# A change to a kernel

A Trainium2 kernel in Tile for eight cores. Each change is traced through the code before it is run; then its result is given, and at the end why.

## The inputs

From the reference program:

~~~python
D_MODEL = 1024
BATCH = 1
SEQ = 256
DEPTH = 2
EPS = 1e-6
D_FF = 4 * D_MODEL
CONV_CH = D_MODEL // 2
CONV_WIDTH = 31
ATTN_HEAD_DIM = 64
ATTN_HEADS = (D_MODEL // 2) // ATTN_HEAD_DIM
ATTN_WIDTH = ATTN_HEADS * ATTN_HEAD_DIM
MOBA_BLOCK = 256
MOBA_TOP_K = 3
MOBA_Q_CHUNK = 32
AB_IN_WIDTH = 2 * CONV_CH + 3 * ATTN_WIDTH
AB_OUT_WIDTH = CONV_CH + ATTN_WIDTH
LRU_WIDTH = D_MODEL
LRU_HEADS = 8
LRU_BLOCK = LRU_WIDTH // LRU_HEADS
LRU_CONV_WIDTH = 4
LRU_C = 8.0
N_EVEN = (DEPTH + 1) // 2
N_ODD = DEPTH // 2
kernel_name = "hybrid_conformer_moba_rglru_block"
_drawn_inputs = setup_float32
def setup_float32(seed: int = 0) -> dict:
    key = jax.random.key(0)
    ks = iter(jax.random.split(key, 32))
    f32 = jnp.float32
    def nrm(shape, fan_in):
        return jax.random.normal(next(ks), shape, f32) * (fan_in ** -0.5)
    def gain(shape):
        return 1.0 + 0.02 * jax.random.normal(next(ks), shape, f32)
    def bias(shape):
        return 0.01 * jax.random.normal(next(ks), shape, f32)
    x = jax.random.normal(next(ks), (BATCH, SEQ, D_MODEL), f32)
    a_c = jax.random.uniform(next(ks), (N_ODD, LRU_WIDTH), f32, 0.9, 0.999)
    a_base = a_c ** (1.0 / LRU_C)
    lam = jnp.log(a_base) - jnp.log1p(-a_base)
    return {
        "x": x,
        "mix_norm": gain((DEPTH, D_MODEL)),
        "mlp_norm": gain((DEPTH, D_MODEL)),
        "w_up": nrm((DEPTH, D_MODEL, D_FF), D_MODEL),
        "w_down": nrm((DEPTH, D_FF, D_MODEL), D_FF),
        "ab_w_in": nrm((N_EVEN, D_MODEL, AB_IN_WIDTH), D_MODEL),
        "ab_conv_w": nrm((N_EVEN, CONV_WIDTH, CONV_CH), CONV_WIDTH),
        "ab_ln_g": gain((N_EVEN, CONV_CH)),
        "ab_ln_b": bias((N_EVEN, CONV_CH)),
        "ab_w_out": nrm((N_EVEN, AB_OUT_WIDTH, D_MODEL), AB_OUT_WIDTH),
        "c_w_in": nrm((N_ODD, D_MODEL, 2 * LRU_WIDTH), D_MODEL),
        "c_conv_w": nrm((N_ODD, LRU_CONV_WIDTH, LRU_WIDTH), LRU_CONV_WIDTH),
        "c_conv_b": bias((N_ODD, LRU_WIDTH)),
        "c_w_r": nrm((N_ODD, LRU_HEADS, LRU_BLOCK, LRU_BLOCK), LRU_BLOCK),
        "c_b_r": bias((N_ODD, LRU_HEADS, LRU_BLOCK)),
        "c_w_i": nrm((N_ODD, LRU_HEADS, LRU_BLOCK, LRU_BLOCK), LRU_BLOCK),
        "c_b_i": bias((N_ODD, LRU_HEADS, LRU_BLOCK)),
        "c_lambda": lam,
        "c_w_out": nrm((N_ODD, LRU_WIDTH, D_MODEL), LRU_WIDTH),
        "final_norm": gain((D_MODEL,)),
    }
def setup_float32(seed=0):
    import zlib
    import numpy as np
    out = dict(_drawn_inputs(seed))
    spreads = {}
    factors = {'mix_norm': 2.85,
     'ab_ln_g': 14.1,
     'ab_ln_b': 27.884,
     'c_conv_b': 23.405,
     'c_b_r': 64.0,
     'c_b_i': 81.824,
     'final_norm': 23.476,
     'mlp_norm': 5.207}
    for name, (base, spread) in spreads.items():
        noise = np.random.default_rng([zlib.crc32(name.encode()), seed]).standard_normal(out[name].shape)
        drawn = base * np.exp(spread * noise) if base else spread * noise
        out[name] = __import__('jax').numpy.asarray(drawn.astype(out[name].dtype))
    for name, factor in factors.items():
        out[name] = (out[name] * factor).astype(out[name].dtype)
    return out
def setup_inputs():
    return {k: jnp.asarray(v).astype(jnp.bfloat16) for k, v in setup_float32(0).items()}
~~~

## The kernel

This version passes the check below. Lines that stand in the diff are not repeated here, as marked.

~~~python
from concourse import mybir
import concourse.bass as bass
from concourse.masks import make_identity
AF = mybir.ActivationFunctionType
OP = mybir.AluOpType
AX = mybir.AxisListType
BF = mybir.dt.bfloat16
F32 = mybir.dt.float32
MESH = ("core_a", "core_b", "hbm")
GROUPS = [list(range(8))]
EPS = 1e-6
LOG_SET = "natural_log_exp_and_others"
def input_shard_spec():
    return {
        "w_up": (None, None, MESH),
        "w_down": (None, MESH, None),
        "ab_conv_w": (None, None, MESH),
        "ab_w_out": (None, None, "hbm"),
        "c_w_out": (None, None, "hbm"),
        "c_conv_w": (None, None, MESH),
        "c_conv_b": (None, MESH),
        "c_w_r": (None, MESH, None, None),
        "c_b_r": (None, MESH, None),
        "c_w_i": (None, MESH, None, None),
        "c_b_i": (None, MESH, None),
        "c_lambda": (None, MESH),
    }
def kernel(tc, ins, outs):
    with tc.sbuf_pool(name="sb", bufs=1) as sb, tc.psum_pool(name="ps", bufs=1) as psp:
        with tc.manual_schedule():
            body(tc, ins, outs, sb, psp)
def body(tc, ins, outs, sb, psp):
# ... lines 33 to 42 stand in the diff
        return psp.tile(shape, dt, name=name, tag="bank%d" % b)
# ... lines 44 to 60 stand in the diff
    xo = st([64, 512], BF, "xo")
    nc.sync.dma_start(out=xo[:], in_=ins["x"][0, bass.ds((pid // 2) * 64, 64), bass.ds(half * 512, 512)])
    wo0 = st([128, 8, 512], BF, "wo0")
    for h in (1, 0):
        for q in range(2):
            nc.sync.dma_start(
                out=wo0[:, 4 * h + 2 * q : 4 * h + 2 * q + 2, :],
                in_=ins["ab_w_out"][0, 512 * h : 512 * h + 512, :].rearrange("(p b) c -> p b c", b=4)[:, 2 * q : 2 * q + 2, :],
            )
    prC = st([8, 128], BF, "prC")
    nc.sync.dma_start(out=prC[0:4, :], in_=ins["c_conv_w"][0])
    for r, nm in ((4, "c_conv_b"), (7, "c_lambda")):
        nc.sync.dma_start(out=prC[r : r + 1, :], in_=ins[nm][:, :])
    for r, nm in ((5, "c_b_r"), (6, "c_b_i")):
        nc.sync.dma_start(out=prC[r : r + 1, :], in_=ins[nm][:, 0, :])
    wup = [st([128, 8, 512], BF, "wup%d" % i) for i in range(2)]
    wdn = [st([128, 4, 1024], BF, "wdn%d" % i) for i in range(2)]
    cwi = st([128, 8, 2, 128], BF, "cwi")
    wri = st([128, 2, 128], BF, "wri")
    wo1 = st([128, 8, 512], BF, "wo1")
    gf = st([128, 256], BF, "gf")
    gate_n = [0]
    def gate(t):
        P.memset(t, 0.0)
    def load_up(i, k0):
        nc.sync.dma_start(out=wup[i][:, k0 : k0 + 2, :], in_=ins["w_up"][i, 128 * k0 : 128 * k0 + 256, :].rearrange("(k p) c -> p k c", p=128))
    def load_dn(i, f):
        nc.sync.dma_start(out=wdn[i][:, f, :], in_=ins["w_down"][i, 128 * f : 128 * f + 128, :])
    def load_cwi():
        csrc = ins["c_w_in"][0].rearrange("(k p) (g c) -> p k g c", p=128, g=2)
        for g in (1, 0):
            for q in range(2):
                nc.sync.dma_start(out=cwi[:, 4 * q : 4 * q + 4, g, :], in_=csrc[:, 4 * q : 4 * q + 4, g, bass.ds(pid * 128, 128)])
        nc.sync.dma_start(out=wri[:, 0, :], in_=ins["c_w_r"][0, 0])
        nc.sync.dma_start(out=wri[:, 1, :], in_=ins["c_w_i"][0, 0])
    def load_wo1():
        for q in range(4):
            nc.sync.dma_start(out=wo1[:, 2 * q : 2 * q + 2, :], in_=ins["c_w_out"][0, 256 * q : 256 * q + 256, :].rearrange("(r p) c -> p r c", p=128))
    def load_gf():
        for q in range(4):
            nc.sync.dma_start(
# ... lines 102 to 109 stand in the diff
    yar = st([128, 4, 64], BF, "yar")
    xg = [st([128, 4, 64], BF, "xg%d" % i) for i in range(2)]
    hx = [[st([128, 8, 2, 64], BF, "hx%d_%d" % (i, p)) for p in range(2)] for i in range(2)]
    dn = [[st([128, 8, 2, 32], BF, "dn%d_%d" % (i, p)) for p in range(4)] for i in range(2)]
    dr = [[st([128, 8, 2, 32], BF, "dr%d_%d" % (i, p)) for p in range(4)] for i in range(2)]
    x2b = st([128, 8, 32], BF, "x2b")
    cx = st([128, 4, 8, 2, 32], BF, "cx")
    r2 = st([128, 32], F32, "r2")
    rb2 = st([128, 8, 32], F32, "rb2")
# ... lines 119 to 126 stand in the diff
        def send(dst, src, pat, kind="rearrange", **kw):
            send_to(dst[:], sem_of[id(dst)], src, pat, kind, **kw)
        def send_to(dst, s, src, pat, kind="rearrange", **kw):
            inc = cc.remote_dma_broadcast_einops(dst, src, remote_sem=s, **{kind: pat}, **kw)
            cc.wait_inc(s, inc, acquire=[dst])
        idb = st([128, 128], BF, "idb")
        make_identity(nc, idb[:])
        onesb = st([128, 128], BF, "onesb")
        V.memset(onesb[:], 1.0)
        wrm = st([128, 512], BF, "wrm")
        V.memset(wrm[:], 0.0)
        pwm = bank([128, 512], F32, 7, "pwm")
# ... lines 139 to 215 stand in the diff
            id2[:].unsqueeze(1).broadcast_to([128, 16, 64]),
            prBT[:, 0:16].unsqueeze(2).broadcast_to([128, 16, 64]),
            op=OP.mult,
# ... lines 219 to 227 stand in the diff
        rbx = st([128, 256], F32, "rbx")
        S.copy(rbx[:], prb[:])
        pqk = bank([128, 256], F32, 4, "pqk")
        for k in range(8):
            T.matmul(pqk[:], win[:, k, 2:4, :], xt[:, k, :], start=(k == 0), stop=(k == 7))
        psc = bank([128, 384], F32, 5, "psc")
        gt = st([64, 256], F32, "gt")
        V.tensor_tensor(gt[:], pvg[64:128, :], rbx[64:128, :], op=OP.mult)
        S.activation(gt[:], gt[:], AF.Tanh, scale=0.5)
        vt = st([64, 256], F32, "vt")
# ... lines 238 to 245 stand in the diff
        T.matmul(psc[:, 128:384], idb[:], bias[:, 128:384], start=False, stop=False, skip_group_check=True)
        pv = bank([128, 2, 64], F32, 2, "pv")
        for i in range(2):
            for k in range(8):
                T.matmul(pv[:, i, :], xt[:, k, 128 * i : 128 * i + 128], win[:, k, 4, :], start=(k == 0), stop=(k == 7))
# ... lines 251 to 265 stand in the diff
        pe = st([128, 384], BF, "pe")
        sl = (slice(0, 128), slice(128, 384))
# ... lines 268 to 347 stand in the diff
                k, c, p = ks[n]
                T.matmul(
                    pz[f][:],
                    wup[i][:, k, 128 * f : 128 * f + 128],
                    hx[i][p][:, c::2, k % 2, :],
                    start=(n == 0),
                    stop=(n == 7),
                )
# ... lines 356 to 524 stand in the diff
            V.tensor_copy(
# ... lines 526 to 569 stand in the diff
~~~

## The check

Each version is built for the chip and then run in the instruction-level simulator with its race detector on. The run must end, and the outputs must be finite and agree with the reference within bounds. A version can fail by a data race, a semaphore race, a deadlock, NaN or inf, wrong values, a read of memory that it has not written, or a refusal by the build. The simulator fills memory that was never written with NaN and refuses most reads of bytes that still belong to an earlier tile. Tile gives a tile its slot at its first write; tiles of one tag take their slots in the order in which the code first writes them, while other ready work may be reordered; a deadlock over slots is found when the kernel is built. The race detector takes semaphore waits and drains, with what follows from them, as order. Queue order serves between TensorE's matmuls and transposes, except in the row-tile case below; on another engine it does not order a compute instruction's write after an earlier compute instruction's read, whatever the distance. It also counts as data races, when nothing orders them, two engines on one PSUM bank and 32-partition quadrant, reads included; two matmuls from different row tiles of one tiling mode into one bank and quadrant; and two Pool instructions in which different Q7 cores both read or both write the same 16 partitions, the cores being counted from each operand's start partition. A wait on an engine's compute instruction covers its earlier compute instructions. Most reads of SBUF or PSUM bytes last written under another tensor's name are refused, padding included.

## Change 1, to the kernel above

~~~diff
--- before.py
+++ after.py
@@ -33,10 +33,6 @@
     nc = tc.nc
     V, S, P, T = nc.vector, nc.scalar, nc.gpsimd, nc.tensor
     out = outs[0]
-    pid = nc.sync.partition_id()
-    half = pid % 2
-    pidv = nc.vector.partition_id()
-    halfv = pidv % 2
     def st(shape, dt, name):
         return sb.tile(shape, dt, name=name)
     def bank(shape, dt, b, name):
@@ -44,17 +40,22 @@
     xs = st([128, 2, 1024], BF, "xs")
     nc.sync.dma_start(out=xs[:, 0, :], in_=ins["x"][0, 0:128, :])
     nc.scalar.dma_start(out=xs[:, 1, :], in_=ins["x"][0, 128:256, :])
+    S.preload_act_table_set("exp_and_others")
     prA = st([16, 128], BF, "prA")
-    nc.sync.dma_start(out=prA[:], in_=ins["mix_norm"][:, :].rearrange("a (k p) -> (a k) p", p=128))
+    nc.scalar.dma_start(out=prA[:], in_=ins["mix_norm"][:, :].rearrange("a (k p) -> (a k) p", p=128))
     prB = st([32, 128], BF, "prB")
     V.memset(prB[:], 0.0)
     nc.scalar.dma_start(out=prB[0:15, :], in_=ins["ab_conv_w"][0, 0:30, :].rearrange("(j two) c -> j (two c)", two=2))
     nc.scalar.dma_start(out=prB[15:16, 0:64], in_=ins["ab_conv_w"][0, 30:31, :])
+    pid = nc.sync.partition_id()
+    half = pid % 2
+    pidv = nc.vector.partition_id()
+    halfv = pidv % 2
     win = st([128, 8, 5, 64], BF, "win")
     wsrc = ins["ab_w_in"][0].rearrange("(k p) (g c) -> p k g c", p=128, g=5)
     for g in (1, 0, 2, 3, 4):
         nc.sync.dma_start(out=win[:, :, g, :], in_=wsrc[:, :, g, bass.ds(pid * 64, 64)])
-    nc.scalar.dma_start(out=prB[16:32, :], in_=ins["mlp_norm"][:, :].rearrange("a (k p) -> (a k) p", p=128))
+    nc.sync.dma_start(out=prB[16:32, :], in_=ins["mlp_norm"][:, :].rearrange("a (k p) -> (a k) p", p=128))
     lnp = st([128, 2, 4], BF, "lnp")
     nc.sync.dma_start(out=lnp[:, 0, :], in_=ins["ab_ln_g"][0].rearrange("(p b) -> p b", b=4))
     nc.sync.dma_start(out=lnp[:, 1, :], in_=ins["ab_ln_b"][0].rearrange("(p b) -> p b", b=4))
@@ -102,8 +103,6 @@
                 out=gf[32 * q : 32 * q + 32, :],
                 in_=ins["final_norm"][256 * q : 256 * q + 256].partition_broadcast(32),
             )
-    load_up(0, 0)
-    load_up(0, 2)
     zc = st([64, 4, 2, 64], BF, "zc")
     ya = st([64, 4, 2, 64], BF, "ya")
     zcr = st([128, 4, 64], BF, "zcr")
@@ -119,8 +118,8 @@
     yc = st([128, 4, 2, 64], BF, "yc")
     ycr = st([128, 8, 64], BF, "ycr")
     fo = st([128, 256], BF, "fo")
-    fr = st([128, 8, 256], BF, "fr")
-    shared = [zcr, yar, *hx[0], *hx[1], *dr[0], *dr[1], rb2, ycr, fr, cx]
+    fr = [st([64, 8, 256], BF, "fr%d" % h) for h in range(2)]
+    shared = [zcr, yar, *hx[0], *hx[1], *dr[0], *dr[1], rb2, ycr, *fr, cx]
     with tc.collective(replica_groups=GROUPS, shared_outs=[t[:] for t in shared], sems=len(shared) + 3) as cc:
         sem_of = {id(t): s for t, s in zip(shared, cc.sems)}
         cx_sems = cc.sems[len(shared) - 1 :]
@@ -139,77 +138,78 @@
         def warm(n, cols=256):
             for _ in range(n):
                 T.matmul(pwm[:, 0:cols], onesb[:], wrm[:, 0:cols], start=True, stop=True)
-        onesf = st([128, 128], F32, "onesf")
-        V.memset(onesf[:], 1.0)
-        onel = st([128, 128], BF, "onel")
-        V.memset(onel[:], 1.0 / 512)
         epst = st([128, 1], F32, "epst")
         V.memset(epst[:], EPS)
         nhalf = st([128, 2], F32, "nhalf")
         V.memset(nhalf[:], -0.5)
+        quart = st([128, 1], F32, "quart")
+        V.memset(quart[:], 0.25)
         stab = st([128, 8], F32, "stab")
         for h in range(8):
             V.memset(stab[:, h : h + 1], 2.0 ** -(h + 1))
-        z2 = st([128, 288], BF, "z2")
-        V.memset(z2[:], 0.0)
-        xp = st([128, 260], BF, "xp")
-        V.memset(xp[:], 0.0)
         slope = st([128, 1], F32, "slope")
         V.tensor_copy(slope[:], stab[:, bass.ds(pidv, 1)])
-        dist = st([128, 384], F32, "dist")
-        P.iota(dist[:, 0:128], [[1, 128]], base=0, channel_multiplier=-1, allow_small_or_imprecise_dtypes=True)
-        P.iota(dist[:, 128:384], [[1, 256]], base=-128, channel_multiplier=-1, allow_small_or_imprecise_dtypes=True)
-        warm(10)
         idf = st([128, 128], F32, "idf")
         V.tensor_copy(idf[:], idb[:])
         id2 = st([128, 64], F32, "id2")
         V.tensor_scalar(id2[0:64, :], idf[0:64, 0:64], 0.5, None, op0=OP.mult)
         V.tensor_scalar(id2[64:128, :], idf[64:128, 64:128], 0.5, None, op0=OP.mult)
+        dist = st([128, 384], F32, "dist")
+        P.iota(dist[:, 0:128], [[1, 128]], base=0, channel_multiplier=-1, allow_small_or_imprecise_dtypes=True)
+        P.iota(dist[:, 128:384], [[1, 256]], base=-128, channel_multiplier=-1, allow_small_or_imprecise_dtypes=True)
         bias0 = st([128, 384], BF, "bias0")
         V.tensor_scalar(bias0[:], dist[:], slope[:], None, op0=OP.mult)
         bias = st([128, 384], BF, "bias")
         P.affine_select(bias[:, 0:128], bias0[:, 0:128], [[-1, 128]], OP.is_ge, -1e30, base=0, channel_multiplier=1)
         P.affine_select(bias[:, 128:384], bias0[:, 128:384], [[-1, 256]], OP.is_ge, -1e30, base=128, channel_multiplier=1)
-        S.preload_act_table_set("exp_and_others")
+        onesf = st([128, 128], F32, "onesf")
+        P.memset(onesf[:], 1.0)
+        onel = st([128, 128], BF, "onel")
+        P.memset(onel[:], 1.0 / 512)
+        z2 = st([128, 288], BF, "z2")
+        P.memset(z2[:], 0.0)
+        xp = st([128, 260], BF, "xp")
+        P.memset(xp[:], 0.0)
         ssq = st([128, 2], F32, "ssq")
         junk0 = st([128, 1024], BF, "junk0")
         junk1 = st([128, 1024], BF, "junk1")
-        S.activation(junk0[:], xs[:, 0, :], AF.Square, scale=1.0 / 32, accum_out=ssq[:, 0:1])
         V.scalar_tensor_tensor(
             junk1[:], xs[:, 1, :], 1.0 / 1024, xs[:, 1, :], op0=OP.mult, op1=OP.mult, accum_out=ssq[:, 1:2]
         )
-        px = [bank([128, 4, 256], BF, q, "px%d" % q) for q in range(2)]
-        def xpose(q, i):
-            for k in range(4):
-                T.transpose(px[q][:, k, 128 * i : 128 * i + 128], xs[:, i, 128 * (4 * q + k) : 128 * (4 * q + k) + 128], idb[:])
-        xpose(0, 0)
+        S.activation(junk0[:], xs[:, 0, :], AF.Square, scale=1.0 / 32, accum_out=ssq[:, 0:1])
+        pxb = [bank([128, 3, 256], BF, b, "px%d" % b) for b in (0, 1, 5)]
+        def px(k):
+            return pxb[k // 3][:, k % 3, :]
+        warm(5)
         prAT = st([128, 16], F32, "prAT")
         ppa = bank([128, 16], BF, 2, "ppa")
-        T.transpose(ppa[:], prA[:], idb[0:16, 0:16])
+        prBT = st([128, 32], F32, "prBT")
+        ppb = bank([128, 32], BF, 6, "ppb")
+        for i in (1, 0):
+            for k in range(8):
+                T.transpose(px(k)[:, 128 * i : 128 * i + 128], xs[:, i, 128 * k : 128 * k + 128], idb[:])
+            if i == 1:
+                T.transpose(ppa[:], prA[:], idb[0:16, 0:16])
+                warm(1)
         V.tensor_copy(prAT[:], ppa[:])
-        xpose(0, 1)
-        xpose(1, 0)
-        xpose(1, 1)
         def gmix(a, k):
             return prAT[:, 8 * a + k : 8 * a + k + 1]
         xt = st([128, 8, 256], BF, "xt")
+        dve_k = (0, 1, 2, 6, 7)
         for k in range(8):
-            src = px[k // 4][:, k % 4, :]
-            if k in (1, 4, 6):
-                S.activation(xt[:, k, :], src, AF.Copy, scale=gmix(0, k))
+            if k in dve_k:
+                V.tensor_scalar(xt[:, k, :], px(k), gmix(0, k), None, op0=OP.mult)
             else:
-                V.tensor_scalar(xt[:, k, :], src, gmix(0, k), None, op0=OP.mult)
-            if k == 3:
+                S.activation(xt[:, k, :], px(k), AF.Copy, scale=gmix(0, k))
+            if k == 1:
                 V.tensor_scalar(ssq[:], ssq[:], EPS, None, op0=OP.add)
                 rx = st([128, 2], F32, "rx")
                 P.tensor_tensor(rx[:], ssq[:], nhalf[:], op=OP.pow)
+        T.transpose(ppb[:], prB[:], idb[0:32, 0:32])
+        V.tensor_copy(prBT[:], ppb[:])
         dg = st([128, 2, 128], F32, "dg")
         for i in range(2):
             V.tensor_scalar(dg[:, i, :], idf[:], rx[:, i : i + 1], None, op0=OP.mult)
-        prBT = st([128, 32], F32, "prBT")
-        ppb = bank([128, 32], BF, 2, "ppb")
-        T.transpose(ppb[:], prB[:], idb[0:32, 0:32])
-        V.tensor_copy(prBT[:], ppb[:])
         dd = st([128, 16, 64], BF, "dd")
         P.tensor_tensor(
             dd[:],
@@ -219,9 +219,10 @@
         )
         def gmlp(a, k):
             return prBT[:, 16 + 8 * a + k : 16 + 8 * a + k + 1]
+        korder = (0, 3, 1, 4, 2, 5, 6, 7)
         pvg = bank([128, 256], F32, 3, "pvg")
-        for k in range(8):
-            T.matmul(pvg[:], win[:, k, 0:2, :], xt[:, k, :], start=(k == 0), stop=(k == 7))
+        for n, k in enumerate(korder):
+            T.matmul(pvg[:], win[:, k, 0:2, :], xt[:, k, :], start=(n == 0), stop=(n == 7))
         prb = bank([128, 256], F32, 6, "prb")
         for i in range(2):
             T.matmul(prb[:, 128 * i : 128 * i + 128], onesf[:], dg[:, i, :], start=True, stop=True)
@@ -238,8 +239,10 @@
         V.tensor_tensor(vt[:], pvg[0:64, :], rbx[0:64, :], op=OP.mult)
         qT = st([64, 256], BF, "qT")
         kT = st([64, 256], BF, "kT")
-        V.scalar_tensor_tensor(z2[0:64, 30:286], gt[:], 1.0, vt[:], op0=OP.add, op1=OP.mult)
-        V.scalar_tensor_tensor(z2[64:128, 29:285], gt[:], 1.0, vt[:], op0=OP.add, op1=OP.mult)
+        for h in range(2):
+            hs_ = slice(128 * h, 128 * h + 128)
+            V.scalar_tensor_tensor(z2[0:64, 30 + 128 * h : 158 + 128 * h], gt[:, hs_], 1.0, vt[:, hs_], op0=OP.add, op1=OP.mult)
+            V.scalar_tensor_tensor(z2[64:128, 29 + 128 * h : 157 + 128 * h], gt[:, hs_], 1.0, vt[:, hs_], op0=OP.add, op1=OP.mult)
         V.scalar_tensor_tensor(qT[:], pqk[0:64, :], 0.125, rbx[0:64, :], op0=OP.mult, op1=OP.mult)
         V.tensor_tensor(kT[:], pqk[64:128, :], rbx[64:128, :], op=OP.mult)
         T.matmul(psc[:, 0:128], idb[:], bias[:, 0:128], start=True, stop=False, skip_group_check=True)
@@ -251,15 +254,25 @@
         vb = st([128, 2, 64], BF, "vb")
         for i in range(2):
             S.activation(vb[:, i, :], pv[:, i, :], AF.Copy, scale=rx[:, i : i + 1])
-        pcv = bank([64, 256], F32, 6, "pcv")
-        for j in range(16):
-            T.matmul(pcv[:], dd[:, j, :], z2[:, 2 * j : 2 * j + 256], start=(j == 0), stop=(j == 15))
+        S.preload_act_table_set(LOG_SET)
+        pcv = [bank([64, 128], F32, b, "pcv%d" % b) for b in (6, 0)]
+        def dup_half(dst, src, h, eng):
+            d = dst[:, 2 * h : 2 * h + 2, :, :]
+            a = src[:].rearrange("p (s t) -> p s t", s=2).unsqueeze(2).broadcast_to([64, 2, 2, 64])
+            if eng is S:
+                S.copy(d, a)
+            else:
+                V.tensor_copy(d, a)
+        for h in range(2):
+            for j in range(16):
+                T.matmul(pcv[h][:], dd[:, j, :], z2[:, 128 * h + 2 * j : 128 * h + 2 * j + 128], start=(j == 0), stop=(j == 15))
+            dup_half(zc, pcv[h], h, (V, S)[h])
+        T.matmul(psc[:, 128:384], qT[:, 128:256], kT[:], start=False, stop=True, skip_group_check=True)
         T.matmul(psc[:, 0:128], qT[:, 0:128], kT[:, 0:128], start=False, stop=True, skip_group_check=True)
-        T.matmul(psc[:, 128:384], qT[:, 128:256], kT[:], start=False, stop=True, skip_group_check=True)
-        pcvv = pcv[:].rearrange("p (s t) -> p s t", s=4)
-        S.copy(zc[:, :, 0, :], pcvv)
-        V.tensor_copy(zc[:, :, 1, :], pcvv)
         send(zcr, zc[:].rearrange("p s d t -> p (s d) t"), "R (a b) S t -> S (R a) b t", sizes={"b": 4})
+        gate(wup[0][0:1, 0, 0:1])
+        for k0 in (0, 4):
+            load_up(0, k0)
         nmx = st([128, 2], F32, "nmx")
         sm = st([128, 2], F32, "sm")
         rs = st([128, 2], F32, "rs")
@@ -268,80 +281,96 @@
         for i in (1, 0):
             V.tensor_reduce(nmx[:, i : i + 1], psc[:, sl[i]], axis=AX.X, op=OP.max, negate=True)
             S.activation(pe[:, sl[i]], psc[:, sl[i]], AF.Exp, bias=nmx[:, i : i + 1], accum_out=sm[:, i : i + 1])
-        S.preload_act_table_set(LOG_SET)
-        ppt = bank([128, 3, 128], BF, 0, "ppt")
+        warm(6)
+        zsq = st([128, 4, 64], BF, "zsq")
+        V.tensor_tensor(zsq[:], zcr[:], zcr[:], op=OP.mult)
+        pst = bank([128, 2, 64], F32, 2, "pst")
+        pst2 = bank([128, 64], F32, 6, "pst2")
+        for b in range(4):
+            T.matmul(pst[:, 0, :], onel[:], zcr[:, b, :], start=(b == 0), stop=(b == 3))
+        for b in range(4):
+            T.matmul(pst2[:], onel[:], zsq[:, b, :], start=(b == 0), stop=(b == 3))
+        mu = st([128, 64], F32, "mu")
+        var = st([128, 64], F32, "var")
+        lnf = st([128, 2, 4], F32, "lnf")
+        ppt = bank([128, 3, 128], BF, 1, "ppt")
         pt = st([128, 3, 128], BF, "pt")
-        warm(8)
-        for i in (1, 0):
-            V.reciprocal(rs[:, i : i + 1], sm[:, i : i + 1])
+        zd = st([128, 4, 64], F32, "zd")
+        rstd = st([128, 64], F32, "rstd")
+        def bc_b(ap):
+            return ap.unsqueeze(1).broadcast_to([128, 4, 64])
+        def probs(i):
             V.tensor_scalar(pe[:, sl[i]], pe[:, sl[i]], rs[:, i : i + 1], None, op0=OP.mult)
             for j in ((1, 2), (0,))[1 - i]:
                 T.transpose(ppt[:, j, :], pe[:, 128 * j : 128 * j + 128], idb[:])
-        V.tensor_copy(pt[:], ppt[:])
-        po = bank([64, 256], F32, 1, "po")
-        T.matmul(po[:, 0:128], vb[:, 0, :], pt[:, 0, :], start=True, stop=True)
-        T.matmul(po[:, 128:256], vb[:, 0, :], pt[:, 1, :], start=True, stop=False)
-        T.matmul(po[:, 128:256], vb[:, 1, :], pt[:, 2, :], start=False, stop=True)
-        pov = po[:].rearrange("p (s t) -> p s t", s=4)
-        S.copy(ya[:, :, 0, :], pov)
-        V.tensor_copy(ya[:, :, 1, :], pov)
-        send(yar, ya[:].rearrange("p s d t -> p (s d) t"), "R (a b) S t -> S (R a) b t", sizes={"b": 4})
-        gate(wup[0][0:1, 4, 0:1])
-        for k0 in (4, 6):
-            load_up(0, k0)
-        for f in range(2):
-            load_dn(0, f)
-        lnf = st([128, 2, 4], F32, "lnf")
-        V.tensor_copy(lnf[:], lnp[:])
-        zsq = st([128, 4, 64], BF, "zsq")
-        S.activation(zsq[:], zcr[:], AF.Square)
-        pst = bank([128, 2, 64], F32, 2, "pst")
-        for b in range(4):
-            T.matmul(pst[:, 0, :], onel[:], zcr[:, b, :], start=(b == 0), stop=(b == 3))
-        for b in range(4):
-            T.matmul(pst[:, 1, :], onel[:], zsq[:, b, :], start=(b == 0), stop=(b == 3))
-        mu = st([128, 64], F32, "mu")
         V.tensor_copy(mu[:], pst[:, 0, :])
-        def bc_b(ap):
-            return ap.unsqueeze(1).broadcast_to([128, 4, 64])
-        zd = st([128, 4, 64], F32, "zd")
-        var = st([128, 64], F32, "var")
+        V.reciprocal(rs[:, 1:2], sm[:, 1:2])
         V.tensor_tensor(var[:], mu[:], mu[:], op=OP.mult)
-        V.tensor_tensor(var[:], pst[:, 1, :], var[:], op=OP.subtract)
+        probs(1)
+        V.tensor_tensor(var[:], pst2[:], var[:], op=OP.subtract)
+        V.reciprocal(rs[:, 0:1], sm[:, 0:1])
         V.tensor_scalar(var[:], var[:], 0.0, None, op0=OP.max)
-        V.tensor_tensor(zd[:], zcr[:], bc_b(mu[:]), op=OP.subtract)
-        rstd = st([128, 64], F32, "rstd")
+        probs(0)
         S.activation(rstd[:], var[:], AF.Ln, bias=epst[:])
         S.activation(rstd[:], rstd[:], AF.Exp, scale=-0.5)
         S.preload_act_table_set("silu_and_others")
+        V.tensor_copy(lnf[:], lnp[:])
+        V.tensor_copy(pt[:], ppt[:])
+        V.tensor_tensor(zd[:], zcr[:], bc_b(mu[:]), op=OP.subtract)
+        po = [bank([64, 128], F32, b, "po%d" % b) for b in (3, 4)]
+        T.matmul(po[1][:], vb[:, 0, :], pt[:, 1, :], start=True, stop=False)
+        T.matmul(po[1][:], vb[:, 1, :], pt[:, 2, :], start=False, stop=True)
+        T.matmul(po[0][:], vb[:, 0, :], pt[:, 0, :], start=True, stop=True)
         V.tensor_tensor(zd[:], zd[:], lnf[:, 0, :].unsqueeze(2).broadcast_to([128, 4, 64]), op=OP.mult)
+        dup_half(ya, po[1], 1, V)
+        dup_half(ya, po[0], 0, V)
+        send(yar, ya[:].rearrange("p s d t -> p (s d) t"), "R (a b) S t -> S (R a) b t", sizes={"b": 4})
+        gate(wup[0][0:1, 2, 0:1])
+        for k0 in (2, 6):
+            load_up(0, k0)
+        load_dn(0, 0)
         V.tensor_tensor(zd[:], zd[:], bc_b(rstd[:]), op=OP.mult)
         V.tensor_tensor(zd[:], zd[:], lnf[:, 1, :].unsqueeze(2).broadcast_to([128, 4, 64]), op=OP.add)
         ycv = st([128, 4, 64], BF, "ycv")
         S.activation(ycv[:], zd[:], AF.Silu)
-        pxo = bank([128, 4, 64], BF, 0, "pxo")
+        pxo = bank([128, 4, 64], BF, 6, "pxo")
         for k in range(4):
             T.transpose(pxo[:, k, :], xo[:, 128 * k : 128 * k + 128], idb[0:64, 0:64])
         xres = st([128, 4, 64], F32, "xres")
         V.tensor_copy(xres[:], pxo[:])
-        for k in range(4):
-            V.tensor_scalar(wup[0][:, k, :], wup[0][:, k, :], gmlp(0, k), None, op0=OP.mult)
-        def out_proj(i, w, rhs_of, order, res):
-            pw = [bank([128, 2, 64], F32, (3, 4)[p], "pw%d_%d" % (i, p)) for p in range(2)]
-            for p in range(2):
-                for mi in range(2):
-                    m = 2 * p + mi
-                    for n, kt in enumerate(order):
-                        T.matmul(pw[p][:, mi, :], w[:, kt, 128 * m : 128 * m + 128], rhs_of(kt), start=(n == 0), stop=(n == 7))
-                V.tensor_tensor(xg[i][:, 2 * p : 2 * p + 2, :], pw[p][:], res[:, 2 * p : 2 * p + 2, :], op=OP.add)
-                send(hx[i][p], xg[i][:, 2 * p : 2 * p + 2, :], "R p m t -> S p R m t", "repeat")
+        warm(10)
+        def scale_w(w, k, g, eng):
+            if eng is S:
+                S.activation(w, w, AF.Copy, scale=g)
+            else:
+                eng.tensor_scalar(w, w, g, None, op0=OP.mult)
+        def scale_up(i, k, eng):
+            scale_w(wup[i][:, k, :], k, gmlp(i, k), eng)
+        def out_proj(i, w, rhs_of, groups, res, before=None):
+            pw = [bank([128, 2, 64], F32, (0, 5)[p], "pw%d_%d" % (i, p)) for p in range(2)]
+            for gi, grp in enumerate(groups):
+                if gi and before:
+                    before()
+                for p in range(2):
+                    for n, kt in enumerate(grp):
+                        for mi in range(2):
+                            m = 2 * p + mi
+                            first = gi == 0 and n == 0 and mi == 0
+                            last = gi == len(groups) - 1 and n == len(grp) - 1
+                            T.matmul(
+                                pw[p][:, mi, :], w[:, kt, 128 * m : 128 * m + 128], rhs_of(kt),
+                                start=first, stop=last, skip_group_check=True,
+                            )
+                    if gi == len(groups) - 1:
+                        V.tensor_tensor(xg[i][:, 2 * p : 2 * p + 2, :], pw[p][:], res[:, 2 * p : 2 * p + 2, :], op=OP.add)
+                        send(hx[i][p], xg[i][:, 2 * p : 2 * p + 2, :], "R p m t -> S p R m t", "repeat")
         def own_x1(i):
             x1 = st([128, 2, 2, 2, 32], F32, "x1_%d" % i)
             for p in range(2):
                 V.tensor_copy(x1[:, :, p, :, :], hx[i][p][:, bass.ds((pidv // 2) * 2, 2), :, bass.ds(halfv * 32, 32)])
             return x1[:].rearrange("p a b c t -> p (a b c) t")
-        def up(i, mid):
-            pz = [bank([128, 256], F32, (5, 6, 0, 1)[f], "pz%d_%d" % (i, f)) for f in range(4)]
+        def up(i):
+            pz = [bank([128, 256], F32, (1, 3, 4, 6)[f], "pz%d_%d" % (i, f)) for f in range(4)]
             hid = [st([128, 256], BF, "hid%d_%d" % (i, f)) for f in range(4)]
             ks = [(0, 0, 0), (1, 0, 0), (4, 1, 0), (5, 1, 0), (2, 0, 1), (3, 0, 1), (6, 1, 1), (7, 1, 1)]
             def mm(f, n):
@@ -356,169 +385,176 @@
             for n in range(4):
                 for f in range(4):
                     mm(f, n)
-            x1 = mid()
+            x1 = own_x1(i)
+            sq = st([128, 8, 32], BF, "sq1_%d" % i)
+            P.tensor_tensor(sq[:], x1, x1, op=OP.mult)
             for f in range(4):
                 for n in range(4, 8):
                     mm(f, n)
                 rl = st([128, 256], F32, "rl%d_%d" % (i, f))
                 S.activation(rl[:], pz[f][:], AF.Relu)
                 V.scalar_tensor_tensor(hid[f][:], pz[f][:], 0.0, rl[:], op0=OP.max, op1=OP.mult)
-            return hid, x1
-        def sq_of(i, x1):
-            sq = st([128, 8, 32], BF, "sq1_%d" % i)
-            P.tensor_tensor(sq[:], x1, x1, op=OP.mult)
-            return sq
-        def stats(i, sq):
+            return hid, x1, sq
+        def down(i, hid, x1, sq, extra):
             pm = bank([128, 32], F32, 2, "pm%d" % i)
             for k in range(8):
                 T.matmul(pm[:], onesb[:], sq[:, k, :], start=(k == 0), stop=(k == 7))
+            pd = {}
+            def mm(m, f):
+                if f == 0:
+                    pd[m] = bank([128, 256], F32, (0, 5, 7, 1, 3, 4, 6, 0)[m], "pd%d_%d" % (i, m))
+                T.matmul(pd[m][:], wdn[i][:, f, 128 * m : 128 * m + 128], hid[f][:], start=(f == 0), stop=(f == 3))
+            def evac(m):
+                src = pd[m][:].rearrange("p (s t) -> p s t", s=8)
+                dst = dn[i][m // 2][:, :, m % 2, :]
+                if m % 2 == 0:
+                    S.copy(dst, src)
+                else:
+                    V.tensor_copy(dst, src)
+                    send(dr[i][m // 2], dn[i][m // 2][:], "R p S m t -> S p R m t")
+            for f in range(4):
+                for m in range(4):
+                    mm(m, f)
+            vv = st([128, 32], F32, "vv%d" % i)
             rq = st([128, 32], F32, "rq%d" % i)
-            V.tensor_scalar(rq[:], pm[:], 1.0 / 1024, EPS, op0=OP.mult, op1=OP.add)
-            V.reciprocal(rq[:], rq[:])
-            return rq
-        def down(i, hid, sq):
-            rq = None
-            for p in range(4):
-                pd = bank([128, 2, 256], F32, (3, 4, 5, 6)[p], "pd%d_%d" % (i, p))
-                for mi in range(2):
-                    m = 2 * p + mi
-                    for f in range(4):
-                        T.matmul(pd[:, mi, :], wdn[i][:, f, 128 * m : 128 * m + 128], hid[f][:], start=(f == 0), stop=(f == 3))
-                    src = pd[:, mi, :].rearrange("p (s t) -> p s t", s=8)
-                    if mi == 0:
-                        S.copy(dn[i][p][:, :, mi, :], src)
-                    else:
-                        V.tensor_copy(dn[i][p][:, :, mi, :], src)
-                send(dr[i][p], dn[i][p][:], "R p S m t -> S p R m t")
-                if p == 1:
-                    rq = stats(i, sq)
-            return rq
-        def reduce_piece(i, p):
-            psu = bank([128, 2, 32], F32, p, "psu%d_%d" % (i, p))
+            xm = st([128, 8, 32], F32, "xm%d" % i)
+            for m in range(4):
+                evac(m)
+            V.tensor_scalar(vv[:], pm[:], 1.0 / 1024, EPS, op0=OP.mult, op1=OP.add)
+            V.tensor_tensor(xm[:], x1, bc_m(vv[:], 8), op=OP.mult)
+            for m in range(4, 8):
+                for f in range(4):
+                    mm(m, f)
+                evac(m)
+                if m == 5:
+                    V.reciprocal(rq[:], vv[:])
+                extra(m)
+            return rq, xm
+        def reduce_start(i, p, xm):
+            psu = bank([128, 2, 32], F32, (2, 5, 1, 3)[p], "psu%d_%d" % (i, p))
+            T.matmul(psu[:], idf[:], xm[:, 2 * p : 2 * p + 2, :], start=True, stop=False)
+            return psu
+        def reduce_piece(i, p, psu):
             for r in range(8):
-                T.matmul(psu[:], idb[:], dr[i][p][:, r, :, :], start=(r == 0), stop=(r == 7))
-            return psu
+                T.matmul(psu[:], idb[:], dr[i][p][:, r, :, :], start=False, stop=(r == 7))
         def bc_m(ap, n):
             return ap.unsqueeze(1).broadcast_to([128, n, 32])
-        def bc_tok(ap, n):
-            return ap.unsqueeze(2).broadcast_to([128, n, 32])
-        warm(8)
         def rhs0(kt):
             return ycv[:, kt, :] if kt < 4 else yar[:, kt - 4, :]
-        out_proj(0, wo0, rhs0, (4, 5, 6, 7, 0, 1, 2, 3), xres)
-        gate(wdn[0][0:1, 2, 0:1])
-        for f in (2, 3):
+        out_proj(0, wo0, rhs0, ((4, 5, 6, 7), (0, 1, 2, 3)), xres, lambda: warm(6))
+        gate(wdn[0][0:1, 1, 0:1])
+        for f in (1, 2, 3):
             load_dn(0, f)
         load_cwi()
-        for k in range(4, 8):
-            S.activation(wup[0][:, k, :], wup[0][:, k, :], AF.Copy, scale=gmlp(0, k))
+        for k in (0, 4, 2, 6):
+            scale_up(0, k, V)
+        for k in (1, 5, 3, 7):
+            scale_up(0, k, S if k in (1, 3) else V)
         S.preload_act_table_set(LOG_SET)
         prCT = st([128, 8], F32, "prCT")
         ppc = bank([128, 8], BF, 2, "ppc")
         T.transpose(ppc[:], prC[:], idb[0:8, 0:8])
         V.tensor_copy(prCT[:], ppc[:])
-        warm(6)
-        hid, x1 = up(0, lambda: own_x1(0))
-        sq = sq_of(0, x1)
-        rq = down(0, hid, sq)
-        for k in range(8):
-            V.tensor_scalar(cwi[:, k, :, :], cwi[:, k, :, :], gmix(1, k), None, op0=OP.mult)
-        sq2 = st([128, 8, 32], BF, "sq2")
-        tg = st([128, 8, 32], F32, "tg")
-        pxr = bank([128, 256], F32, 4, "pxr")
-        pg = bank([128, 256], F32, 5, "pg")
-        pm2 = bank([128, 32], F32, 6, "pm2")
-        def cmm(p):
-            for k in (2 * p, 2 * p + 1):
-                for g, ps in ((1, pxr), (0, pg)):
-                    T.matmul(ps[:], cwi[:, k, g, :], cx[:, p, :, k % 2, :], start=(k == 0), stop=(k == 7))
-        def smm(p):
-            for k in (2 * p, 2 * p + 1):
-                T.matmul(pm2[:], onesb[:], sq2[:, k, :], start=(k == 0), stop=(k == 7))
-        warm(4)
-        for p in range(4):
-            psu = reduce_piece(0, p)
-            ms = slice(2 * p, 2 * p + 2)
-            V.tensor_tensor(tg[:, ms, :], psu[:], bc_m(rq[:], 2), op=OP.mult)
-            V.tensor_tensor(x2b[:, ms, :], tg[:, ms, :], x1[:, ms, :], op=OP.add)
-            send_to(cx[:, p], cx_sems[p], x2b[:, ms, :], "R p m t -> S p R m t", "repeat")
-            S.activation(sq2[:, ms, :], x2b[:, ms, :], AF.Square, scale=1.0 / 32)
-            if p:
-                smm(p - 1)
-        cmm(0)
-        cmm(1)
-        smm(3)
-        S.activation(r2[:], pm2[:], AF.Ln, bias=epst[:])
-        S.activation(r2[:], r2[:], AF.Exp, scale=-0.5)
-        send(rb2, r2[:], "R p t -> S p R t", "repeat")
-        gate(wo1[0:1, 0, 0:1])
-        load_wo1()
-        for k0 in (0, 2, 4, 6):
-            load_up(1, k0)
-        load_gf()
-        cmm(2)
-        cmm(3)
+        warm(8)
+        hid, x1, sq = up(0)
+        lam = prCT[:, 7:8]
+        ch = st([128, 4], F32, "ch")
+        bh = st([128, 2], F32, "bh")
         dc = st([128, 4, 128], BF, "dc")
+        def extra0(m):
+            for k in (2 * m - 8, 2 * m - 7):
+                scale_w(cwi[:, k, :, :], k, gmix(1, k), (S, V)[k % 2])
+            if m == 6:
+                V.tensor_scalar(ch[:, 0:1], lam, -1.0, 0.0, op0=OP.mult, op1=OP.max)
+                V.scalar_tensor_tensor(ch[:, 1:2], lam, -1.0, lam, op0=OP.mult, op1=OP.min)
+                V.tensor_scalar(bh[:], prCT[:, 5:7], 0.5, None, op0=OP.mult)
+                S.activation(ch[:, 2:3], ch[:, 1:2], AF.Exp)
+                S.activation(ch[:, 2:3], ch[:, 2:3], AF.Ln, bias=1.0)
+            if m == 7:
+                V.tensor_tensor(ch[:, 2:3], ch[:, 2:3], ch[:, 0:1], op=OP.add)
+                V.tensor_scalar(ch[:, 3:4], ch[:, 2:3], -4.0, None, op0=OP.mult)
+        rq, xm = down(0, hid, x1, sq, extra0)
         P.tensor_tensor(
             dc[:],
             idf[:].unsqueeze(1).broadcast_to([128, 4, 128]),
             prCT[:, 0:4].unsqueeze(2).broadcast_to([128, 4, 128]),
             op=OP.mult,
         )
-        lam = prCT[:, 7:8]
-        c1 = st([128, 4], F32, "c1")
-        V.tensor_scalar(c1[:, 0:1], lam, -1.0, 0.0, op0=OP.mult, op1=OP.max)
-        V.scalar_tensor_tensor(c1[:, 1:2], lam, -1.0, lam, op0=OP.mult, op1=OP.min)
-        S.activation(c1[:, 2:3], c1[:, 1:2], AF.Exp)
-        S.activation(c1[:, 2:3], c1[:, 2:3], AF.Ln, bias=1.0)
-        V.tensor_tensor(c1[:, 2:3], c1[:, 2:3], c1[:, 0:1], op=OP.add)
-        V.tensor_scalar(c1[:, 0:1], c1[:, 2:3], -8.0, None, op0=OP.mult)
-        V.tensor_scalar(c1[:, 1:2], c1[:, 2:3], -16.0, None, op0=OP.mult)
+        sq2 = st([128, 8, 32], BF, "sq2")
+        pxr = bank([128, 256], F32, 4, "pxr")
+        pg = bank([128, 256], F32, 6, "pg")
+        pm2 = bank([128, 32], F32, 0, "pm2")
+        def cmm(p):
+            for g, ps in ((1, pxr), (0, pg)):
+                for k in (2 * p, 2 * p + 1):
+                    T.matmul(ps[:], cwi[:, k, g, :], cx[:, p, :, k % 2, :], start=(k == 0), stop=(k == 7))
+        def smm(p):
+            for k in (2 * p, 2 * p + 1):
+                T.matmul(pm2[:], onesb[:], sq2[:, k, :], start=(k == 0), stop=(k == 7))
+        psus = [reduce_start(0, p, xm) for p in range(4)]
+        warm(2)
+        for p in range(4):
+            reduce_piece(0, p, psus[p])
+            if p:
+                smm(p - 1)
+            if p < 3:
+                warm(1)
+            ms = slice(2 * p, 2 * p + 2)
+            V.tensor_tensor(x2b[:, ms, :], psus[p][:], bc_m(rq[:], 2), op=OP.mult)
+            send_to(cx[:, p], cx_sems[p], x2b[:, ms, :], "R p m t -> S p R m t", "repeat")
+            S.activation(sq2[:, ms, :], x2b[:, ms, :], AF.Square, scale=1.0 / 32)
+        cmm(0)
+        smm(3)
+        S.activation(r2[:], pm2[:], AF.Ln, bias=epst[:])
+        S.activation(r2[:], r2[:], AF.Exp, scale=-0.5)
+        S.preload_act_table_set("exp_and_others")
+        send(rb2, r2[:], "R p t -> S p R t", "repeat")
+        gate(wo1[0:1, 0, 0:1])
+        load_wo1()
+        for k0 in (0, 4, 2, 6):
+            load_up(1, k0)
+        load_gf()
+        cmm(1)
+        cmm(2)
+        cmm(3)
+        warm(3)
         rbf = rb2[:].rearrange("p r t -> p (r t)")
         V.tensor_tensor(xp[:, 3:259], pxr[:], rbf, op=OP.mult)
-        pc4 = bank([128, 256], F32, 0, "pc4")
+        pc4 = bank([128, 256], F32, 2, "pc4")
         for j in range(4):
             T.matmul(pc4[:], dc[:, j, :], xp[:, j : j + 256], start=(j == 0), stop=(j == 3))
-        gq = st([128, 256], F32, "gq")
-        V.tensor_tensor(gq[:], pg[:], rbf, op=OP.mult)
+        gh = st([128, 256], F32, "gh")
+        V.scalar_tensor_tensor(gh[:], pg[:], 0.5, rbf, op0=OP.mult, op1=OP.mult)
         xc = st([128, 256], BF, "xc")
         V.tensor_scalar(xc[:], pc4[:], prCT[:, 4:5], None, op0=OP.add)
-        pri = bank([128, 2, 256], F32, 1, "pri")
+        pri = [bank([128, 256], F32, b, "pri%d" % b) for b in (5, 1)]
         for j in range(2):
-            T.matmul(pri[:, j, :], wri[:, j, :], xc[:], start=True, stop=True)
+            T.matmul(pri[j][:], wri[:, j, :], xc[:], start=True, stop=True)
         gs = st([128, 256], F32, "gs")
-        P.tensor_tensor(gs[:], gq[:], gq[:], op=OP.mult)
+        P.tensor_tensor(gs[:], gh[:], gh[:], op=OP.mult)
         C0 = 2.0 * 0.7978845608028654
-        P.tensor_scalar(gs[:], gs[:], C0 * 0.044715, C0, op0=OP.mult, op1=OP.add)
-        P.tensor_tensor(gs[:], gs[:], gq[:], op=OP.mult)
-        P.tensor_scalar(gs[:], gs[:], -40.0, None, op0=OP.max)
-        zri = st([128, 2, 256], F32, "zri")
+        P.tensor_scalar(gs[:], gs[:], C0 * 4 * 0.044715, C0, op0=OP.mult, op1=OP.add)
+        P.tensor_tensor(gs[:], gs[:], gh[:], op=OP.mult)
         sg = st([128, 2, 256], F32, "sg")
         aa = st([128, 256], F32, "aa")
+        a2 = st([128, 256], F32, "a2")
         mt = st([128, 256], F32, "mt")
-        for j in range(2):
-            V.tensor_scalar(zri[:, j, :], pri[:, j, :], prCT[:, 5 + j : 6 + j], -40.0, op0=OP.add, op1=OP.max)
-        S.activation(sg[:, 0, :], zri[:, 0, :], AF.Exp, scale=-1.0)
-        S.activation(sg[:, 0, :], sg[:, 0, :], AF.Ln, bias=1.0)
-        S.activation(sg[:, 1, :], zri[:, 1, :], AF.Exp, scale=-1.0)
-        S.activation(sg[:, 0, :], sg[:, 0, :], AF.Exp, scale=-1.0)
-        S.activation(sg[:, 1, :], sg[:, 1, :], AF.Ln, bias=1.0)
-        S.activation(mt[:], sg[:, 0, :], AF.Exp, scale=c1[:, 1:2])
-        S.activation(sg[:, 1, :], sg[:, 1, :], AF.Exp, scale=-1.0)
-        S.activation(mt[:], mt[:], AF.Ln, scale=-0.99999994, bias=1.0)
-        S.activation(aa[:], sg[:, 0, :], AF.Exp, scale=c1[:, 0:1])
-        S.activation(mt[:], mt[:], AF.Exp, scale=0.5)
-        S.activation(gs[:], gs[:], AF.Exp, scale=-1.0)
-        S.activation(gs[:], gs[:], AF.Ln, bias=1.0)
-        S.activation(gs[:], gs[:], AF.Exp, scale=-1.0)
         ix = st([128, 256], F32, "ix")
-        V.tensor_tensor(ix[:], sg[:, 1, :], xc[:], op=OP.mult)
+        gg = st([128, 256], BF, "gg")
+        hs = st([128, 256], BF, "hs")
+        S.activation(sg[:, 0, :], pri[0][:], AF.Tanh, scale=0.5, bias=bh[:, 0:1])
+        S.activation(aa[:], sg[:, 0, :], AF.Exp, scale=ch[:, 3:4], bias=ch[:, 3:4])
+        S.activation(sg[:, 1, :], pri[1][:], AF.Tanh, scale=0.5, bias=bh[:, 1:2])
+        S.activation(gs[:], gs[:], AF.Tanh)
+        S.preload_act_table_set("sqrt_and_others")
+        V.tensor_tensor(a2[:], aa[:], aa[:], op=OP.mult)
+        V.scalar_tensor_tensor(ix[:], sg[:, 1, :], 1.0, xc[:], op0=OP.add, op1=OP.mult)
+        S.activation(mt[:], a2[:], AF.Sqrt, scale=-0.25, bias=quart[:])
+        V.scalar_tensor_tensor(gg[:], gs[:], 1.0, gh[:], op0=OP.add, op1=OP.mult)
         V.tensor_tensor(ix[:], ix[:], mt[:], op=OP.mult)
-        hs = st([128, 256], F32, "hs")
         V.tensor_tensor_scan(hs[:], aa[:], ix[:], 0.0, op0=OP.mult, op1=OP.add)
-        P.tensor_tensor(gq[:], gq[:], gs[:], op=OP.mult)
         dup = lambda t: t[:].rearrange("p (s t) -> p s t", s=4).unsqueeze(2).broadcast_to([128, 4, 2, 64])
-        V.tensor_tensor(yc[:], dup(hs), dup(gq), op=OP.mult)
+        V.tensor_tensor(yc[:], dup(hs), dup(gg), op=OP.mult)
         send(ycr, yc[:].rearrange("p s d t -> p (s d) t"), "R p S t -> S p R t")
         res1 = st([128, 4, 64], F32, "res1")
         for a in range(2):
@@ -526,44 +562,51 @@
                 res1[:, 2 * a : 2 * a + 2, :].rearrange("p m (r t) -> p m r t", r=2),
                 cx[:, bass.ds(halfv * 2 + a, 1), bass.ds((pidv // 2) * 2, 2), :, :].rearrange("p o r m t -> p (o m) r t"),
             )
-        for k in range(8):
-            if k % 2:
-                S.activation(wup[1][:, k, :], wup[1][:, k, :], AF.Copy, scale=gmlp(1, k))
-            else:
-                V.tensor_scalar(wup[1][:, k, :], wup[1][:, k, :], gmlp(1, k), None, op0=OP.mult)
-        warm(10)
-        out_proj(1, wo1, lambda kt: ycr[:, kt, :], range(8), res1)
+        for k in (0, 4, 2, 6):
+            scale_up(1, k, V)
+        for k in (1, 5, 3, 7):
+            scale_up(1, k, S)
+        warm(24)
+        out_proj(1, wo1, lambda kt: ycr[:, kt, :], (range(8),), res1)
         gate(wdn[1][0:1, 0, 0:1])
         for f in range(4):
             load_dn(1, f)
-        warm(6)
-        hid, x3 = up(1, lambda: own_x1(1))
-        sq3 = sq_of(1, x3)
-        rq = down(1, hid, sq3)
+        warm(8)
+        hid, x3, sq3 = up(1)
+        rq, xm = down(1, hid, x3, sq3, lambda m: None)
         pft = bank([128, 256], BF, 4, "pft")
-        pms = bank([128, 1], F32, 5, "pms")
+        pms = bank([128, 1], F32, 6, "pms")
         sq4 = st([128, 8, 4, 32], BF, "sq4")
         x4 = st([128, 8, 32], BF, "x4")
-        warm(4)
-        for p in range(4):
-            psu = reduce_piece(1, p)
-            ms = slice(2 * p, 2 * p + 2)
-            V.tensor_tensor(tg[:, ms, :], psu[:], bc_m(rq[:], 2), op=OP.mult)
-            V.tensor_tensor(x4[:, ms, :], tg[:, ms, :], x3[:, ms, :], op=OP.add)
-            S.activation(sq4[:, ms, :, :], x4[:, ms, :].unsqueeze(2).broadcast_to([128, 2, 4, 32]), AF.Square, scale=1.0 / 32)
+        def fin_t(p):
             for mi in range(2):
-                m = 2 * p + mi
-                T.transpose(pft[32 * p : 32 * p + 32, 128 * mi : 128 * mi + 128], x4[:, m, :], idb[:])
+                T.transpose(pft[32 * p : 32 * p + 32, 128 * mi : 128 * mi + 128], x4[:, 2 * p + mi, :], idb[:])
+        def fin_s(p):
             for m in (2 * p, 2 * p + 1):
                 T.matmul(pms[:], sq4[:, m, :, :], onesb[:, 0:1], start=(m == 0), stop=(m == 7))
+        psus = [reduce_start(1, p, xm) for p in range(4)]
+        warm(2)
+        for p in range(4):
+            reduce_piece(1, p, psus[p])
+            if p:
+                fin_t(p - 1)
+                fin_s(p - 1)
+            ms = slice(2 * p, 2 * p + 2)
+            V.tensor_tensor(x4[:, ms, :], psus[p][:], bc_m(rq[:], 2), op=OP.mult)
+            S.activation(sq4[:, ms, :, :], x4[:, ms, :].unsqueeze(2).broadcast_to([128, 2, 4, 32]), AF.Square, scale=1.0 / 32)
+        fin_t(3)
+        fin_s(3)
         rf = st([128, 1], F32, "rf")
-        S.activation(rf[:], pms[:], AF.Ln, bias=epst[:])
-        S.activation(rf[:], rf[:], AF.Exp, scale=-0.5)
+        S.activation(rf[:], pms[:], AF.Sqrt, bias=epst[:])
+        V.reciprocal(rf[:], rf[:])
         V.scalar_tensor_tensor(fo[:], pft[:], rf[:], gf[:], op0=OP.mult, op1=OP.mult)
-        send(fr, fo[:], "R p c -> S p R c", "repeat")
-        for q in range(4):
-            eng = (nc.sync, nc.scalar)[q % 2]
-            eng.dma_start(
-                out=out[0, :, 256 * q : 256 * q + 256].rearrange("(r t) c -> t r c", t=32),
-                in_=fr[32 * q : 32 * q + 32, :, :],
-            )
+        for h in range(2):
+            send(fr[h], fo[64 * h : 64 * h + 64, :], "R p c -> S p R c", "repeat")
+        for h in range(2):
+            for q in range(2):
+                eng = (nc.sync, nc.scalar)[q]
+                c0 = 512 * h + 256 * q
+                eng.dma_start(
+                    out=out[0, :, c0 : c0 + 256].rearrange("(r t) c -> t r c", t=32),
+                    in_=fr[h][32 * q : 32 * q + 32, :, :],
+                )
~~~

### Trace

1. Hunks in order.
   - Partition ids: `pid`, `half`, `pidv`, `halfv` move below the first loads. `prA` goes to the scalar queue and the `prB[16:32]` load to sync. An `exp_and_others` preload comes early.
   - The early `load_up(0, 0)` and `load_up(0, 2)` go.
   - `fr` becomes two [64, 8, 256] tiles, and `shared` grows by one.
   - Constants: `onesf`, `onel`, `z2`, `xp` move to Pool memsets; `quart` is new. `px` becomes three bank tiles (0, 1, 5) and `ppb` takes bank 6.
   - `korder` reorders the `pvg` sum. `z2` is written by halves. `pcv` splits over banks 6 and 0.
   - Attention and LayerNorm are interleaved: `pst` 2, `pst2` 6, `ppt` 1, `po` 3 and 4, `pxo` 6.
   - `out_proj` uses banks 0 and 5 with one start per bank. `up` uses 1, 3, 4, 6. `down` gives every m its own bank: `(0, 5, 7, 1, 3, 4, 6, 0)[m]`.
   - `reduce_start` adds x·v through `idf` into banks 2, 5, 1, 3.
   - The gates become tanh and sqrt forms. The ending sends two halves of `fo`.

2. Are the ids defined before use? `xs`, `prA` and `prB` loads use none. `win` uses `pid` after its new definition, and `slope` uses `pidv` later. Closed.

3. Does the semaphore list still fit? `sems=len(shared) + 3` with `cx` last gives `cx_sems = cc.sems[len(shared) - 1 :]` four entries, one for each p. Each `fr[h]` has its own id and semaphore.

4. Is the output mapping kept? Earlier partition 32q+t held columns 256q for q in 0..3. Now `fo[64h : 64h+64]` goes to `fr[h]`, and row 32q+t for q in 0..1 goes to column `c0 = 512 * h + 256 * q`. At h=1, q=1 that is fo rows 96..127 and column 768. Same mapping.

5. The early banks in TensorE order. `pxb[2]` in bank 5 is read for k=6,7 before `psc` first writes bank 5. `ppb` in bank 6 is copied to `prBT` before `prb`. `ppa` in bank 2 is copied before `pv`. `pcv[1]` in bank 0 follows `px` tile 0, whose k=0..2 reads are over. `ppt` in bank 1 follows px tile 1. `po` in 3 and 4 follows `pvg` and `pqk`, read for `gt`, `vt`, `qT`, `kT`. `pst2` in bank 6 follows `pcv[0]`, and `pxo` follows `pst2`, read in `var`. Each predecessor's last use is earlier in the code, so these close.

6. Does the single start in `out_proj` serve both `mi` halves? For p=0, the first matmul (`gi=0, n=0, mi=0`) has start. The Trainium skill's PSUM page states that `first_mm` clears bits over the whole 2 KiB bank on the quadrants written, so `mi=1` then overwrites its columns and later ones add. The `warm(6)` between groups goes to bank 7. The numbers are right. `psc` does the same with its `start=False` part.

7. Is the new algebra consistent? `xm = x1 * vv`, then `psu = xm + sum dr`, times `rq = 1/vv`, gives x1 + sum/vv, equal to the earlier form. With r = (1+tanh)/2, `aa = exp(-4·sp·tanh - 4·sp)` equals exp(-8·sp·r). `mt = sqrt(0.25 - 0.25·a²)` is half the earlier root, and `ix` uses tanh+1 = 2i, so the product agrees. `gh = g/2`: `4 * 0.044715 * gh²` is 0.044715·g². Then `gs*gh` is half of 2·0.798·(…)·g, the tanh argument, and `(tanh+1)*gh` is the GELU. Closed.

8. Are operands legal? `idf` and `xm` are both fp32 in SBUF; `quart`, `bh`, `ch` are [128, 1] columns written before use. The Pool ops on `gs`, `gh`, `dc` and `sq` touch SBUF only. `hs` is now a bf16 scan output. The Trainium skill does not name a refusal for that; it states that VectorE computes internally in fp32. A small doubt remains for the builder.

9. Now `down`, and bank 7. The pool is `bufs=1`, and `bank` returns `psp.tile(..., tag="bank%d" % b)`, so tag bank7 has one slot. It holds `pwm = bank([128, 512], F32, 7, "pwm")`, first written by `warm(5)`. The function `warm` writes that same tile each time: `T.matmul(pwm[:, 0:cols], ...)`. Before the change no other tile used tag bank7; `pd` used 3 to 6.

10. Trips of `down(0, ...)`: f=0, m=0 writes `pd0_0` in bank 0, after `pw0_0` was read by the residual add. m=1 takes bank 5, after `pw0_1`. m=2 takes tag bank7 for `pd0_2`. Its first write needs the slot that `pwm` holds. Could `pwm` be done by then? After `down(0, ...)` the code writes `warm(2)`, `warm(1)` inside the reduce loop, `warm(3)`, `warm(24)`, `warm(8)`, and a final `warm(2)` after the second `down`. All of them write `pwm`. A tile's release depends on all its accessors, so the slot is freed only after the last of these.

11. Can those later warms run before `pd0_2`? The body runs under `tc.manual_schedule()`, and the warms sit on the same TensorE stream behind it. On that stream `warm(2)` follows `reduce_start`, which reads `xm`. TensorE would have to pass the f=0, m=2 matmul, which waits for `pwm` to be released, which waits for matmuls queued after it. That is a cycle.

12. Is `pwm` rebound to a fresh tile anywhere? The changed lines contain no `pwm =`, and every line left out from the kernel beyond the definition stands in the diff. So no new tile exists and the cycle stands. `pd1_2` in the second layer would ask for the same slot again, before the final `warm(2)`.

13. The remaining banks. `pd[7]` reuses bank 0 after `evac(0)`, which stands earlier; `pm2` in bank 0 follows `evac(7)`. `psu` in 2, 5, 1, 3 follows `pm` and pd 1, 3, 4, each evacuated. `pri` in 5 and 1 follows psu 1 and 2. `pft` in 4 and `pms` in 6 follow pd 5 and 6. These close.

14. Weighing: the algebra, semaphores and output mapping hold. The bf16 scan output is a slight possibility of a refusal. The certain fault is tag bank7: `pd0_2` asks for the only slot while `pwm` still has later writes behind it. The build's slot allocation is expected to report a deadlock, before anything runs.

Verdict before the run: it deadlocks (chance of passing: 5 in 100).

### Result

The version deadlocked.

~~~text
concourse.bass_interp.DeadlockException: Deadlock detected!
Tile pd0_2_630 (needed by I-631, InstMatmult from kernel.py::406) is waiting for a slot of tag 'bank7' of pool 'ps' (bufs=1); all of that tag's slots are held by pwm_194.
If the tiles on a line above must be live at the same time, raise bufs= for their tag or give some of them another tag.
Core 0, ins I-633, InstMatmult from kernel.py::406 deadlocked waiting for instruction I-631, InstMatmult from kernel.py::406 to start in instruction I-633
Core 0, ins I-634, InstMatmult from kernel.py::406 deadlocked waiting for instruction I-633, InstMatmult from kernel.py::406 to start in instruction I-634
Core 0, ins I-639, InstMatmult from kernel.py::406 deadlocked waiting for instruction I-638, InstMatmult from kernels/tile_own_3
~~~

## Trying a fix

Steps 9 to 12 found it: `pd0_2_630`, written first by I-631, wants the one slot of tag bank7 that `pwm_194` holds, because later `warm` calls still write `pwm`. The `7` in the bank tuple of `down` sets it off; `pd1_2` would repeat it.

~~~diff
--- before.py
+++ after.py
@@ -403,5 +403,5 @@
             def mm(m, f):
                 if f == 0:
-                    pd[m] = bank([128, 256], F32, (0, 5, 7, 1, 3, 4, 6, 0)[m], "pd%d_%d" % (i, m))
+                    pd[m] = bank([128, 256], F32, (0, 5, 3, 1, 4, 6, 0, 5)[m], "pd%d_%d" % (i, m))
                 T.matmul(pd[m][:], wdn[i][:, f, 128 * m : 128 * m + 128], hid[f][:], start=(f == 0), stop=(f == 3))
             def evac(m):
~~~

Bank 7 goes back to `pwm` alone in both layers. The first four `pd` tiles take 0, 5, 3, 1, where `pw` and `pz` are read earlier in the code. Banks 4 and 6 follow `pz`; m=6 and m=7 reuse 0 and 5 after `evac(0)` and `evac(1)`. The later `psu`, `pm2`, `pxr` and `pg` follow evacuations already issued. What remains is a fault elsewhere in this large change that the deadlock hid. Chance of passing: 77 in 100.

The patched version passed the check.

The run confirms that moving `pd` off bank 7 cures the fault for the check; the patched version was not run on a chip. By the code, in bank 3, `pd0_2` now waits for the reads of `pz[1]` that make `hid[1]`, and m=7 waits for `evac(1)`. The lifetime of `pwm`, which `warm` writes, is the other place to mend.

## Why change 1 failed

The deciding rule is Tile's: a tile gives up its slot only after all its accessors, and a tag of pool `ps`, with `bufs=1`, has one slot. The single `pwm` is therefore live from its first warm matmul to its last, and no other tile of its tag can be first written in between. Before the change `pwm` was harmless because no other tile used tag bank7; `pd` used banks `(3, 4, 5, 6)[p]`.

On a chip. The build stops while the instructions are being ordered, so no program exists and nothing reaches a chip.

The trace in hindsight. Steps 9 to 11 decided it: tag, single slot, and later warm writes queued behind the `m == 2` matmul. Step 1 is false where it says that `down` gives every m its own bank: m=0 and m=7 both take bank 0, as step 13 itself uses. The verdict does not rest on that. Step 12's claim that `pwm` is never rebound leans on the marks saying that the omitted lines stand in the diff; the message names `pwm_194` as the holder of the slot. Step 14's doubt about the bf16 output `hs` is settled for build and simulator: the patched version passed with the same scan. The stall forecast for `pd1_2` was not run to a message, since the first layer deadlocked before it; the patch takes that tile off the tag too.

To carry over. When a change gives a PSUM tag of a `bufs=1` pool to a second tile, list every later read or write of the tile that already holds it. One reused handle, such as a warm-up target, keeps the slot until its last access. A tile first written in between deadlocks when one of those later accesses cannot run before that first write, as here where both stand in TensorE's stream.
